# A change to a kernel

A Trainium2 kernel in raw Bass. Each change is traced through the code before it is run; then its result is given, and at the end why.

## The inputs

From the reference program:

~~~python
D_MODEL = 1024
BATCH = 1
SEQ = 256
DEPTH = 2
GRID_W = 64
CTX_LEN = 256
N_MIXERS = 2
RET_HEADS = 4
RET_QK_DIM = D_MODEL // RET_HEADS
RET_V_DIM = 2 * D_MODEL // RET_HEADS
RET_CHUNK = 128
NAT_HEAD_DIM = 32
NAT_HEADS = D_MODEL // NAT_HEAD_DIM
NAT_WIN_ROWS = 8
NAT_WIN_COLS = 16
MLP_HIDDEN = 4 * D_MODEL
ROPE_BASE = 10000.0
LN_EPS = 1e-5
DN_ALPHA = (2.0 * DEPTH) ** 0.25
DN_BETA = (8.0 * DEPTH) ** -0.25
N_RET_LAYERS = (DEPTH + 1) // 2
N_NAT_LAYERS = DEPTH // 2
PLE_DIM = 256
D_FF = 2752
M_HEADS = 4
M_HEAD_DIM = 256
M_WIDTH = M_HEADS * M_HEAD_DIM
M_CHUNK = 64
CONV_K = 4
A_Q_HEADS = 16
A_KV_HEADS = 4
A_HEAD_DIM = 64
A_GROUP = A_Q_HEADS // A_KV_HEADS
A_WIDTH = A_Q_HEADS * A_HEAD_DIM
A_KV_WIDTH = A_KV_HEADS * A_HEAD_DIM
WINDOW = 128
A_BLOCK = 128
EPS = 1e-6
N_IN = 4 * M_WIDTH + 2 * M_HEADS + A_WIDTH + 2 * A_KV_WIDTH + 2 * D_MODEL
_drawn_inputs = setup_inputs
def setup_inputs(seed=0):
    out = dict(first_inputs(seed))
    for name, value in second_inputs(seed + 1).items():
        if name != "x":
            out[name + "_2"] = value
    return out
def setup_inputs(seed=0):
    import zlib
    import numpy as np
    out = dict(_drawn_inputs(seed))
    spreads = {}
    factors = {'ada_b': 3.061,
     'nat_rpb': 8.0,
     'ffn1_norm_2': 3.969,
     'mix_norm_2': 3.4,
     'm_conv_b_2': 52.312,
     'm_igate_b_2': 200.0,
     'm_out_norm_2': 5.407,
     'a_q_norm_2': 8.0,
     'a_k_norm_2': 8.0,
     'a_sinks_2': 39.318,
     'ffn2_norm_2': 4.056,
     'ple_norm_2': 36.355}
    for name, (base, spread) in spreads.items():
        noise = np.random.default_rng([zlib.crc32(name.encode()), seed]).standard_normal(out[name].shape)
        drawn = base * np.exp(spread * noise) if base else spread * noise
        out[name] = jnp.asarray(drawn.astype(out[name].dtype))
    for name, factor in factors.items():
        out[name] = (out[name] * factor).astype(out[name].dtype)
    return out
~~~

## The kernel

This version passes the check below. Parts that the changes do not touch are left out, as marked.

~~~python
from contextlib import ExitStack
import numpy as np
import concourse.bass as bass
from concourse import mybir
F32 = mybir.dt.float32
F32R = mybir.dt.float32r
ALU = mybir.AluOpType
ACT = mybir.ActivationFunctionType
AX = mybir.AxisListType.X
P = 128
D = 1024
KT = D // P
T = 256
TT = T // P
BANK = 512
# ... lines 16 to 31 left out
MLP_CHUNKS = 4
# ... lines 33 to 35 left out
MH = 4
# ... lines 37 to 39 left out
AHD = 64
CONV_K = 4
BIG = -1e30
RING = 3
N_LAYER_DMAS = 14
BLOCK = 2048
O_QK, O_V, O_O, O_I, O_AQ, O_AK, O_GM, O_GA = 0, 2048, 3072, 4096, 4104, 5128, 5640, 6664
C_ID, C_ROPE, C_WIN, C_PAIR, C_HEAD, C_ABS, C_REL, C_MF, C_MB, C_TRI = 0, 128, 264, 328, 330, 334, 718, 1102, 1486, 1870
# ... lines 48 to 56 left out
def constants():
# ... lines 58 to 70 left out
    c[0:4, C_PAIR:C_PAIR + 2] = np.tile(np.eye(2), (2, 1))
# ... lines 72 to 83 left out
    def __init__(self, sem, name, loop, unit=1):
        self.sem, self.name, self.loop, self.unit = sem, name, loop, unit
        self.sent = self.taken = 0
    def up(self):
        self.sent += self.unit
        return self.unit
    def at(self, value):
        assert value > 0, self.name
        i, step = self.loop.get("i"), PER_LAYER.get(self.name, 0)
        return value if i is None or not step else i * step + value
    def now(self):
        return self.at(self.sent)
    def next(self, n=1):
        self.taken += n * self.unit
        return self.at(self.taken)
def build(nc, a, out, upto=99, counts=None):
    loop = {}
    with ExitStack() as ctx:
        def sb(name, shape, dt=F32):
            return ctx.enter_context(nc.sbuf_tensor(name, shape, dt))
        signals = {}
        def signal(name, unit=1):
            signals[name] = Signal(ctx.enter_context(nc.semaphore(name)), name, loop, unit)
            return signals[name]
        psum = ctx.enter_context(nc.psum_tensor("psum", [P, 8, BANK], F32))
        raw = sb("raw", [P, RING, BLOCK])
        wgt_hi = sb("wgt_hi", [P, RING, BLOCK], F32R)
        wgt_lo = sb("wgt_lo", [P, RING, BLOCK], F32R)
        X = sb("X", [P, 4, D])
        xh = sb("xh", [P, KT, 2 * T], F32R)
        xl = sb("xl", [P, KT, 2 * T], F32R)
        yh = sb("yh", [P, 4096], F32R)
        yl = sb("yl", [P, 4096], F32R)
        W = sb("W", [P, 13200])
# ... lines 118 to 133 stand in the diff
        act_part = signal("act_part")
        dve_part = signal("dve_part")
        act_own = signal("act_own")
        dve_own = signal("dve_own")
        pool_own = signal("pool_own")
        high_done = signal("high_done")
        split_done = signal("split_done")
        x_ready = signal("x_ready")
# ... lines 142 to 154 left out
        raw_in = [signal(f"raw_in{s}", 16) for s in range(RING)]
# ... lines 156 to 166 left out
        units = {}
        blocks, split_blocks = [], []
# ... lines 169 to 171 left out
        def open_unit(pe, key, owner):
            b = min((k for k in range(8) if not bank["last"][k] or "full" in units[bank["last"][k]]),
                    key=lambda k: units[bank["last"][k]]["full"] if bank["last"][k] else 0)
            if bank["last"][b]:
                last = units[bank["last"][b]]
                pe.wait_ge(freed[last["owner"]].sem, freed[last["owner"]].at(last["freed"]))
            assert key not in units, key
            units[key] = {"bank": b, "owner": owner}
            bank["last"][b] = key
            return psum[:, b, :]
        def close_unit(key, ins):
            u = units[key]
            owned[u["owner"]] += 1
# ... lines 185 to 191 stand in the diff
            return freed[units[key]["owner"]].at(units[key]["freed"])
        def filled(key):
            return psum_full.at(units[key]["full"])
# ... lines 195 to 209 stand in the diff
            split_blocks[s]["release"] = (weights_used, weights_used.sent) if key is None else (psum_full, units[key]["full"])
        def wblock(w, k0, kn, c0, cn):
            return lambda i: w[k0 * P:(k0 + kn) * P, c0:c0 + cn].rearrange("(k p) n -> p k n", p=P)
        def lblock(w, k0, kn, c0, cn):
            return lambda i: w[i][k0 * P:(k0 + kn) * P, c0:c0 + cn].rearrange("(k p) n -> p k n", p=P)
        def view(lo, a_, b_):
            return W[:, lo:lo + a_ * b_].rearrange("p (a b) -> p a b", a=a_)
        gate_b, ln_gb = view(0, 2, D), view(2048, 2, D)
        r_tab, r_strip = view(2048, 4, 384), view(3584, 2, 384)
# ... lines 219 to 225 stand in the diff
        n_prob, n_probT = view(10240, N_BUFS, 512), X[:, 2:4, :].rearrange("p a (b n) -> p (a b) n", n=512)
        nat_steps = [(qt, h) for h in range(NAT_HEADS) for qt in range(TT)]
        tri = W[:, 0:384]
        l_rows, sink, gbias = W[:, 12976:13104], W[:, 13104:13120], W[:, 13120:13128]
        l_p = view(640, TT, 256)
# ... lines 231 to 258 left out
        block = ctx.enter_context(nc.Block())
        start = {}
        @block.tensor
        def _(pe):
            def mm(o, l, r, start_, stop):
                return pe.matmul(o, l, r, start=start_, stop=stop, skip_group_check=True)
# ... lines 265 to 268 left out
            def transposes(key, owner, tiles):
                o = open_unit(pe, key, owner)
                at = 0
                for t in tiles:
                    n, m = t.shape
                    ins = pe.transpose(o[0:m, at:at + n], t, ident[0:n, 0:n])
                    at += n
                close_unit(key, ins)
            def tokens_by_features(name, kts, col0, ncols, tts, oh, ol, owner, mkblock, split_k=None, after=None, ready=None):
                split_k = split_k or [(k, min(4, kts - k)) for k in range(0, kts, 4)]
                for c in range(ncols // BANK):
                    outs = {}
                    for k0, kn_ in split_k:
                        wh, wl, n = take_block(pe, mkblock(k0, kn_, col0 + c * BANK, BANK))
# ... lines 283 to 299 left out
            def features_by_tokens(name, col0, ntiles, n_tok, owner, mkblock, base=0, after=None, ready=None):
                for g in range(ntiles // 2):
                    wh, wl, n = take_block(pe, mkblock(0, KT, col0 + g * 2 * P, 2 * P))
                    for j in range(2):
                        key = (name, base + 2 * g + j)
                        o = open_unit(pe, key, owner)
                        for kt in range(KT):
                            if ready and g == j == 0:
                                pe.wait_ge(out_of(ready(kt)), emptied(ready(kt)))
                            ins = mm3(o[:, 0:n_tok], wh[:, kt, j * P:(j + 1) * P], wl[:, kt, j * P:(j + 1) * P],
                                      xh[:, kt, 0:n_tok], xl[:, kt, 0:n_tok], kt == 0, kt == KT - 1)
                        close_unit(key, ins)
# ... lines 312 to 346 stand in the diff
                        o = open_unit(pe, key, "act")
                        for j in range(4):
                            col = mod[:, layer, part, 4 * c + j, s:s + 1]
                            ins = mm(o[:, j * P:(j + 1) * P], col.to_broadcast([P, P]), ident, True, True)
                        close_unit(key, ins)
# ... lines 352 to 355 left out
                                                  for kt in range(per * u, per * u + per) for tt in tts])
                return lambda kt: (name, kt // per)
# ... lines 358 to 398 stand in the diff
                    n = T if s < 2 else 2 * T
                    o = open_unit(pe, ("rs", h, s), "dve")
# ... lines 401 to 408 stand in the diff
                    if tt < 2:
                        pairs = [(s, rs[:, s, tt * P:(tt + 1) * P]) for s in range(4)]
# ... lines 411 to 421 left out
                tokens_by_features(("ry", h), 4, 0, D, range(4), hid(yh, 2 * T), hid(yl, 2 * T), "dve",
                                   lambda k0, kn_, c0, cn: wblock(a["ret_w_o"][0], 4 * h + k0, kn_, c0, cn),
                                   ready=lambda kt: ("ron", h, kt))
            gates(0, 5, 2)
            pe.wait_ge(x_ready.sem, x_ready.next(4))
            mlp(0, range(4), features_of("h0m", X, range(4)))
# ... lines 428 to 437 stand in the diff
                if qt == 0:
                    pe.wait_ge(q_ready.sem, q_ready.next())
                o = open_unit(pe, ("ns", n), "act")
                close_unit(("ns", n), mm(o, n_q[:, h % 2, qt * P:(qt + 1) * P], nk[:, h // 4, :], True, True))
# ... lines 442 to 472 left out
            pe.wait_ge(x_ready.sem, x_ready.next(2))
# ... lines 474 to 488 left out
            def feed_forward(n, ready):
                gate, up, down = (a[f"ffn{n}_w_{x}_2"] for x in ("gate", "up", "down"))
                for g in range(FF_GROUPS):
                    cn, at = (2 * P, P) if g < FF_GROUPS - 1 else (D_FF - 2 * P * g, P // 2)
                    outs = {}
                    for half, w in ((0, gate), (1, up)):
                        wh, wl, s = take_block(pe, lblock(w, 0, KT, g * 2 * P, cn))
# ... lines 496 to 511 left out
                def rows(k0, kn_, c0, cn):
# ... lines 513 to 518 left out
            def hybrid_layer():
# ... lines 520 to 523 left out
                wb = lambda *k: lblock(w, *k)
                ready = normed("mx")
                for g in range(8):
                    wh, wl, s = take_block(pe, wb(0, KT, O_QK + g * 2 * P, 2 * P))
# ... lines 528 to 536 left out
                wh, wl, s = take_block(pe, wb(0, KT, O_I, 2 * MH))
# ... lines 538 to 651 left out
                wh, wl, s = take_block(pe, lblock(a["ple_proj_w_2"], 0, 2, 0, D))
# ... lines 653 to 660 left out
            with pe.Fori(0, DEPTH) as i:
                loop["i"] = i
                pe.wait_ge(act_out.sem, act_out.at(owned["act"]))
                pe.wait_ge(dve_out.sem, dve_out.at(owned["dve"]))
# ... lines 665 to 669 left out
        def _(act):
            def act_(o, i, f=ACT.Copy, **k):
                return nc.scalar.activation(o, i, f, **k)
            def operand(key, dst, affine=()):
                act.wait_ge(psum_full.sem, filled(key))
                o = bank_of(key)
                for n, (c, sc, sh) in enumerate(affine):
                    ins = act_(o[:, c[0]:c[1]], o[:, c[0]:c[1]], ACT.Identity, scale=sc, bias=sh)
                if affine:
                    ins.then_inc(act_own.sem, act_own.up())
# ... lines 680 to 686 stand in the diff
                    if streams == 2:
                        operand((name, kt), xh[:, kt, :],
                                [((s * T, (s + 1) * T), m(1, s), m(0, s)) for s in range(2)])
                    elif kt % 2:
                        k0 = kt - 1
# ... lines 692 to 706 stand in the diff
                for s in range(streams):
                    for c in range(2):
                        act.wait_ge(psum_full.sem, filled(("gate", layer, part, s, c)))
                        o = bank_of(("gate", layer, part, s, c))
                        act_(gate_b[:, s, c * BANK:(c + 1) * BANK], o).then_inc(act_out.sem, act_out.up())
# ... lines 712 to 720 stand in the diff
                    act_(o, o, ACT.Relu).then_inc(act_own.sem, act_own.up())
                    act.wait_ge(act_own.sem, act_own.now())
                    act_(o, o, ACT.Square).then_inc(act_own.sem, act_own.up())
# ... lines 724 to 731 stand in the diff
                    src = a["nat_rpb"][0, h]
                    src = bass.AP(src.tensor, src.offset + (5 - rr) * NAT_BIAS_COLS + 15 - (GRID_W - 1),
                                  [[1, GRID_W], [NAT_BIAS_COLS, 6], [1, GRID_W]])
                    act.dma_start(dst, src).then_inc(bias_in[h % 2].sem, bias_in[h % 2].up())
            for r, x, n in ((0, a["c"], 8), (8, a["c_ctx"].unsqueeze(0), 8), (16, a["ada_b"][0:1], 48), (64, a["ada_b"][1:2], 48)):
                act.dma_start(W[r:r + n, 0:P], x.rearrange("a (r n) -> (a r) n", n=P)).then_inc(rows_in.sem, rows_in.up())
            act.dma_start(cst[:, :], a["consts"][:, 0:C_ABS]).then_inc(const_in.sem, const_in.up())
            act.dma_start(small[:, 0:8], a["ret_decay"].rearrange("a b h -> a (b h)").to_broadcast([P, 8])).then_inc(decay_in.sem, decay_in.up())
            act.dma_start(X[:, 0:TT, :], a["x"][0].rearrange("(t p) n -> p t n", p=P)).then_inc(x_in.sem, x_in.up())
            act.dma_start(X[:, TT:2 * TT, :], a["ctx"][0].rearrange("(t p) n -> p t n", p=P)).then_inc(x_in.sem, x_in.up())
# ... lines 742 to 753 stand in the diff
                    act.wait_ge(dve_part.sem, dve_part.next())
# ... lines 755 to 761 left out
                act_(r_exp[:, 3, :], r_tab[:, 1, :], ACT.Exp, scale=b_pos, bias=b256).then_inc(act_part.sem, act_part.up())
                for name, dst in (("rq", rq), ("rk", rk)):
                    for d in range(2):
# ... lines 765 to 768 left out
                        if prev in units:
                            act.wait_ge(out_of(prev), emptied(prev))
                        sw = r_swap[:, d, :]
# ... lines 772 to 782 stand in the diff
                if h == 0:
# ... lines 784 to 792 left out
            for t in range(KT):
                act.wait_ge(psum_full.sem, filled(("nq", t)))
                act_(rows_of(nq[:, t, :]), turned(bank_of(("nq", t))[:, 0:T]), scale=NAT_HD ** -0.5).then_inc(act_out.sem, act_out.up())
# ... lines 796 to 808 stand in the diff
                    qt, h = nat_steps[n]
                    c = 32 * qt + h
                    act.wait_ge(dve_part.sem, dve_part.next())
                    if n >= N_BUFS:
                        act.wait_ge(psum_full.sem, psum_full.at(units[("nt", n - N_BUFS)]["full"]))
                    o = psum[:, units[("ns", n)]["bank"], :]
                    act_(n_prob[:, n % N_BUFS, :], o, ACT.Exp, bias=small[:, 192 + c:193 + c],
                                      accum_out=small[:, 256 + c:257 + c]).then_inc(act_out.sem, act_out.up())
# ... lines 817 to 819 left out
                if 0 <= m < n_steps:
# ... lines 821 to 824 left out
                    act_(n_probT[:, m % N_BUFS, :], bank_of(("nt", m))).then_inc(act_out.sem, act_out.up())
                m = n - N_LAG
                if m >= 0 and m % 8 == 7:
                    kt = m // 8
                    act.wait_ge(psum_full.sem, filled(("no", kt)))
                    act_(rows_of(yh[:, kt * T:(kt + 1) * T]), turned(bank_of(("no", kt))[:, 0:T])).then_inc(act_part.sem, act_part.up())
# ... lines 831 to 836 left out
            def normed(name, col, final):
# ... lines 838 to 844 left out
                ins.then_inc(act_part.sem, act_part.up())
                for u in range(4):
# ... lines 847 to 850 left out
                    ins.then_inc(act_part.sem, act_part.up())
            def feed_forward(n):
                for t in range(FF_TILES):
# ... lines 854 to 857 left out
                    act_(f_sil[:, t % 2, :], o[:, 0:T], ACT.Silu).then_inc(act_part.sem, act_part.up())
            def hybrid_layer():
                act.wait_ge(psum_full.sem, filled(("lvec",)))
                act_(vt[:, 0:V_ROWS], bank_of(("lvec",))[:, 0:V_ROWS]).then_inc(act_out.sem, act_out.up())
# ... lines 862 to 922 left out
                for c in range(2):
                    for tt in range(TT):
                        act.wait_ge(psum_full.sem, filled(("ga", c, tt)))
                        act_(sig_g[:, tt, c * BANK:(c + 1) * BANK], bank_of(("ga", c, tt)), ACT.Sigmoid).then_inc(act_out.sem, act_out.up())
                for u in range(4):
                    act.wait_ge(psum_full.sem, filled(("qT", u)))
                    o = bank_of(("qT", u)).rearrange("p (j t) -> p j t", j=2)
                    act_(qT[:, 2 * u:2 * u + 2, :], o, scale=vt[:, V_AQ:V_AQ + 1]).then_inc(act_out.sem, act_out.up())
                for u in range(2):
                    act.wait_ge(psum_full.sem, filled(("kT", u)))
                    o = bank_of(("kT", u)).rearrange("p (j t) -> p j t", j=2)
                    act_(kT[:, 2 * u:2 * u + 2, :], o, scale=vt[:, V_AK:V_AK + 1]).then_inc(act_out.sem, act_out.up())
                for n in range(len(a_groups) + LAG):
                    if n < len(a_groups):
# ... lines 937 to 939 left out
                        if n >= A_BUFS:
                            act.wait_ge(psum_full.sem, psum_full.at(units[("at", n - A_BUFS)]["full"]))
# ... lines 942 to 948 left out
                        act_(es, es, ACT.Exp).then_inc(act_out.sem, act_out.up())
                    m = n - LAG
                    if m >= 0 and units[("at", m)]["owner"] == "act":
                        act.wait_ge(psum_full.sem, filled(("at", m)))
# ... lines 953 to 955 left out
                        act_(a_buf(a_probT, m), bank_of(("at", m))).then_inc(act_out.sem, act_out.up())
# ... lines 957 to 964 left out
                for c in range(2):
                    for tt in range(TT):
                        act.wait_ge(psum_full.sem, filled(("pg", c, tt)))
                        act_(sig_g[:, tt, c * BANK:(c + 1) * BANK], bank_of(("pg", c, tt)), ACT.Sigmoid).then_inc(act_out.sem, act_out.up())
# ... lines 969 to 975 left out
        def _(dve):
            v = nc.vector
            split = {"next": 0, "limit": start["split"]}
            def keep_up(key, ahead=2):
                u = units[key]
# ... lines 981 to 986 stand in the diff
                    if s - RING >= split["base"]:
                        sig, val = split_blocks[s - RING]["release"]
                        dve.wait_ge(sig.sem, sig.at(val))
                    r = raw[:, b["slot"], :size]
                    v.tensor_copy(wgt_hi[:, s % RING, :size], r).then_inc(high_done.sem, high_done.up())
                    dve.wait_ge(high_done.sem, high_done.now())
                    v.tensor_tensor(wgt_lo[:, s % RING, :size], r, wgt_hi[:, s % RING, :size], ALU.subtract).then_inc(split_done.sem, split_done.up())
            split["base"] = 0
            def low(key, dst_lo, dst_hi, ahead=2):
# ... lines 996 to 998 left out
                dve.wait_ge(act_part.sem, act_part.next())
                n = int(np.prod(dst_lo.shape[1:]))
                v.tensor_tensor(dst_lo, like(o[:, 0:n], dst_lo), dst_hi, ALU.subtract).then_inc(dve_out.sem, dve_out.up())
            def like(o, dst):
                return o if len(dst.shape) == 2 else o.rearrange("p (a b) -> p a b", a=dst.shape[1])
            def low_scaled(key, cols, lo, hi):
# ... lines 1005 to 1007 left out
                dve.wait_ge(act_part.sem, act_part.next())
                for j, c in enumerate(cols):
                    ins = v.scalar_tensor_tensor(out=lo(j), in0=o[:, j * T:(j + 1) * T], scalar=vt[:, c:c + 1],
                                                 in1=hi(j), op0=ALU.mult, op1=ALU.subtract)
                ins.then_inc(dve_out.sem, dve_out.up())
            def low_x(name, tts):
                for u in range(KT // (4 // len(tts))):
                    if len(tts) == 4:
# ... lines 1016 to 1030 stand in the diff
                ins.then_inc(dve_own.sem, dve_own.up())
                dve.wait_ge(dve_own.sem, dve_own.now())
            def add_gated(key, tt, c, gate, ahead=2):
                keep_up(key, ahead)
# ... lines 1035 to 1038 left out
                v.tensor_tensor(o, o, gate_b[:, s, c * BANK:(c + 1) * BANK], ALU.mult).then_inc(dve_own.sem, dve_own.up())
                dve.wait_ge(dve_own.sem, dve_own.now())
                x = X[:, tt, c * BANK:(c + 1) * BANK]
                v.tensor_tensor(x, o, x, ALU.add).then_inc(dve_out.sem, dve_out.up())
            def add_and_norm(tts, key, gate):
                stats = small[:, 32:32 + 12 * len(tts)].rearrange("p (t s) -> p t s", t=len(tts))
                for c in range(2):
                    for tt in tts:
                        add_gated(key(c, tt), tt, c, gate, 2 - 2 * c)
                        x, st, mv = X[:, tt, :], stats[:, tt, :], small[:, 80 + 2 * tt:82 + 2 * tt]
                        dve.wait_ge(dve_out.sem, dve_out.now())
                        v.bn_stats(st[:, 6 * c:6 * c + 6], X[:, tt, c * BANK:(c + 1) * BANK]).then_inc(dve_own.sem, dve_own.up())
# ... lines 1051 to 1055 left out
                        v.tensor_scalar(small[:, 88 + tt:89 + tt], mv[:, 1:2], LN_EPS, None, ALU.add).then_inc(var_ready.sem, var_ready.up())
                        if tt == tts[0]:
                            dve.wait_ge(ln_in.sem, ln_in.next(2))
                        v.scalar_tensor_tensor(out=x, in0=x, scalar=mv[:, 0:1], in1=ln_gb[:, 0, :],
                                               op0=ALU.subtract, op1=ALU.mult).then_inc(dve_own.sem, dve_own.up())
                        dve.wait_ge(dve_own.sem, dve_own.now())
                        dve.wait_ge(rstd_dve.sem, rstd_dve.next())
                        v.scalar_tensor_tensor(out=x, in0=x, scalar=small[:, 92 + tt:93 + tt], in1=ln_gb[:, 1, :],
                                               op0=ALU.mult, op1=ALU.add).then_inc(x_ready.sem, x_ready.up())
            def mlp(layer, tts):
                n = len(tts) * P
                for c in range(MLP_CHUNKS):
# ... lines 1068 to 1070 left out
                    if c == MLP_CHUNKS - 1:
                        add_and_norm(tts, lambda g, tt: (("down", layer, c), g, tt), gate)
                    else:
# ... lines 1074 to 1081 stand in the diff
            dve.wait_ge(act_part.sem, act_part.next())
            v.tensor_copy(vt[:, 0:112], o[:, 0:112]).then_inc(dve_out.sem, dve_out.up())
            dve.wait_ge(dve_out.sem, dve_out.now())
# ... lines 1085 to 1095 stand in the diff
            for h in range(RET_HEADS):
                dve.wait_ge(act_part.sem, act_part.next())
                v.tensor_tensor(r_exp[:, 0, :], r_exp[:, 0, :], r_tab[:, 2, :], ALU.mult)
                v.tensor_tensor(r_exp[:, 1, :], r_exp[:, 1, :], r_tab[:, 3, :], ALU.mult)
                v.tensor_tensor(r_exp[:, 2, :], r_exp[:, 2, :], r_exp[:, 3, :], ALU.add).then_inc(dve_own.sem, dve_own.up())
# ... lines 1101 to 1104 left out
                for name, dst in (("rq", rq), ("rk", rk)):
                    for d in range(2):
# ... lines 1107 to 1109 left out
                        dve.wait_ge(act_part.sem, act_part.next())
# ... lines 1111 to 1121 left out
                        v.tensor_tensor(lat, lat, sw, ALU.add).then_inc(dve_out.sem, dve_out.up())
                for s in range(4):
# ... lines 1124 to 1128 left out
                    strip = r_strip[:, 0 if s < 2 else 1, lo:lo + T]
                    ins = v.tensor_tensor(rs[:, s, :], o[:, 0:T], strip, ALU.mult)
# ... lines 1131 to 1137 stand in the diff
                    dve.wait_ge(psum_full.sem, filled(("ro", h, tt)))
                    o = bank_of(("ro", h, tt))
# ... lines 1140 to 1146 left out
                v.tensor_scalar(small[:, 88:92], mv.rearrange("p (t s) -> p t s", s=2)[:, :, 1], LN_EPS, None, ALU.add).then_inc(var_ready.sem, var_ready.up())
# ... lines 1148 to 1154 left out
                for tt in range(4):
                    dve.wait_ge(out_of((("rg", h), 0, tt)), emptied((("rg", h), 0, tt)))
                    o = psum[:, units[("ro", h, tt)]["bank"], :]
                    v.tensor_tensor(rg[:, tt, :], o, rg[:, tt, :], ALU.mult).then_inc(dve_out.sem, dve_out.up())
# ... lines 1159 to 1169 left out
            prescale(range(4))
            v.memset(small[:, 321:322], 0.0).then_inc(tab_free.sem, tab_free.up())
# ... lines 1172 to 1179 stand in the diff
                if this:
                    qt, h = nat_steps[n]
                    keep_up(("ns", n))
# ... lines 1183 to 1188 left out
                    v.tensor_tensor(rows4(o[:, 0:T]), rows4(o[:, 0:T]), b, ALU.add).then_inc(dve_own.sem, dve_own.up())
# ... lines 1190 to 1209 left out
                if m >= 0 and m % 8 == 7:
# ... lines 1211 to 1213 left out
                    dve.wait_ge(act_part.sem, act_part.next())
                    v.tensor_tensor(rows_of(yl[:, kt * T:(kt + 1) * T]), turned(bank_of(("no", kt))[:, 0:T]),
                                    rows_of(yh[:, kt * T:(kt + 1) * T]), ALU.subtract).then_inc(dve_out.sem, dve_out.up())
# ... lines 1217 to 1227 left out
            def normed(name, col, last=None):
                if last:
                    keep_up(last, 1)
                dve.wait_ge(act_part.sem, act_part.next())
                v.tensor_tensor(small[:, 84:86], small[:, 80:82], small[:, 82:84], ALU.add).then_inc(dve_own.sem, dve_own.up())
                dve.wait_ge(dve_own.sem, dve_own.now())
                v.tensor_scalar(small[:, 84:86], small[:, 84:86], 1.0 / D, EPS, ALU.mult, ALU.add).then_inc(var_ready.sem, var_ready.up())
# ... lines 1235 to 1264 left out
            def hybrid_layer():
# ... lines 1266 to 1369 left out
                for name in (("aq", 0), ("aq", 1), ("ak", 0)):
                    for tt in range(TT):
# ... lines 1372 to 1383 left out
                        if name[0] == "aq":
                            dst = qn[:, tt, name[1] * BANK:(name[1] + 1) * BANK].rearrange("p (h d) -> p h d", d=AHD)
                            v.tensor_tensor(dst, x, r, ALU.mult).then_inc(dve_out.sem, dve_out.up())
                        else:
                            dst = kn[:, tt, :].rearrange("p (h b d) -> p h b d", b=2, d=AHD)
# ... lines 1389 to 1392 left out
                for n in range(len(a_groups) + N_LAG):
# ... lines 1394 to 1414 left out
                        dve.wait_ge(psum_full.sem, filled(("at", m)))
# ... lines 1416 to 1418 left out
                        v.tensor_copy(a_buf(a_probT, m), bank_of(("at", m))).then_inc(dve_out.sem, dve_out.up())
                    done = n - N_LAG
                    if done >= 0:
# ... lines 1422 to 1424 left out
                        if m % per == per - 1:
# ... lines 1426 to 1436 left out
                            dst = U[:, qt, u * BANK:(u + 1) * BANK].rearrange("p (h d) -> p h d", h=8)
# ... lines 1438 to 1477 left out
        def _(pool):
# ... lines 1479 to 1489 left out
            def load_vectors(layer):
                rows = [(V_FFN1, "ffn1_norm_2"), (V_MIX, "mix_norm_2"), (V_CW, "m_conv_w_2"), (V_CB, "m_conv_b_2"),
# ... lines 1492 to 1496 left out
                for r, name in ((V_AQ, "a_q_norm_2"), (V_AK, "a_k_norm_2")):
                    for c in (0, AHD):
                        pool.dma_start(l_rows[r:r + 1, c:c + AHD], a[name][layer].unsqueeze(0)).then_inc(lay_in.sem, lay_in.up())
                pool.dma_start(sink, a["a_sinks_2"][layer].unsqueeze(0).to_broadcast([P, AH])).then_inc(lay_in.sem, lay_in.up())
                pool.dma_start(gbias[:, 0:MH], a["m_igate_b_2"][layer].unsqueeze(0).to_broadcast([P, MH])).then_inc(lay_in.sem, lay_in.up())
                pool.dma_start(gbias[:, MH:2 * MH], a["m_fgate_b_2"][layer].unsqueeze(0).to_broadcast([P, MH])).then_inc(lay_in.sem, lay_in.up())
# ... lines 1503 to 1512 left out
            for h in range(NAT_HEADS):
                if h >= 2:
                    pool.wait_ge(psum_full.sem, filled(("ns", 2 * (h - 2) + 1)))
                g.tensor_scalar(n_q[:, h % 2, :], nq[:, h // 4, :], cst[:, C_HEAD + h % 4:C_HEAD + h % 4 + 1], None, ALU.mult).then_inc(q_ready.sem, q_ready.up())
# ... lines 1517 to 1519 left out
                g.tensor_tensor(b, b, win, ALU.add).then_inc(bias_ready.sem, bias_ready.up())
# ... lines 1521 to 1546 left out
        def _(sp):
            def load(n):
                b = blocks[n]
                if n >= RING:
# ... lines 1551 to 1557 stand in the diff
            if upto >= 1:
                assert all(blocks[start["blocks"] - 1 - k]["release"][0] is split_done for k in range(RING))
# ... lines 1560 to 1565 left out
                sp.wait_ge(dve_out.sem, end)
                sp.wait_ge(lay_in.sem, 16 * N_LAYER_DMAS * (1 + DEPTH))
            else:
                sp.wait_ge(x_ready.sem, x_ready.sent)
# ... lines 1570 to 1592 left out
~~~

## The check

Each version is built for the chip and then run in the instruction-level simulator with its race detector on. The run must end, and the outputs must be finite and agree with the reference within bounds. A version can fail by a data race, a semaphore race, a deadlock, NaN or inf, wrong values, a read of memory that it has not written, or a refusal by the build. The simulator fills memory that was never written with NaN and refuses most reads of bytes that still belong to an earlier tile. The race detector takes semaphore waits and drains, with what follows from them, as order. Queue order serves between TensorE's matmuls and transposes, except in the row-tile case below; on another engine it does not order a compute instruction's write after an earlier compute instruction's read, whatever the distance. It also counts as data races, when nothing orders them, two engines on one PSUM bank and 32-partition quadrant, reads included; two matmuls from different row tiles of one tiling mode into one bank and quadrant; and two Pool instructions in which different Q7 cores both read or both write the same 16 partitions, the cores being counted from each operand's start partition. A wait on an engine's compute instruction covers its earlier compute instructions. Most reads of SBUF or PSUM bytes last written under another tensor's name are refused, padding included.

## Change 1, to the kernel above

~~~diff
--- before.py
+++ after.py
@@ -118,16 +118,13 @@
         cst = sb("cst", [P, C_ABS])
         vt = sb("vt", [P, P])
         mod = sb("mod", [P, DEPTH, 6, KT, 2])
-        silc = sb("silc", [P, KT, 2])
-        sil4 = sb("sil4", [P, KT, 4], F32R)
+        silc = sb("silc", [P, 48])
         small = sb("small", [P, 352])
         yh_pad, yl_pad = xh[0:P // 2, 5, T:2 * T], xl[0:P // 2, 5, T:2 * T]
         ident = cst[:, C_ID:C_ID + P]
-        pair_sum = cst[0:4, C_PAIR:C_PAIR + 2]
         U = X[:, 2:4, :]
         psum_full = signal("psum_full")
         weights_used = signal("weights_used")
-        rows_used = signal("rows_used")
         values_done = signal("values_done")
         act_out = signal("act_out")
         dve_out = signal("dve_out")
@@ -185,7 +182,7 @@
             u["freed"] = owned[u["owner"]]
             ins.then_inc(psum_full.sem, psum_full.up())
             u["full"] = psum_full.sent
-            u["need"] = len(split_blocks)
+            u["need"], u["taken"] = len(split_blocks), len(blocks)
         def out_of(key):
             return freed[units[key]["owner"]].sem
         def emptied(key):
@@ -195,15 +192,23 @@
         def bank_of(key):
             return psum[:, units[key]["bank"], :]
         def take_block(pe, source):
+            s, block = len(split_blocks), fetch(source)
+            block["release"] = (split_done, s + 1)
+            split_blocks.append({"block": block, "release": None})
+            view = lambda t: t[:, s % RING, :block["size"]].rearrange("p (a b) -> p a b", a=block["shape"][1])
+            pe.wait_ge(split_done.sem, split_done.at(s + 1))
+            return view(wgt_hi), view(wgt_lo), s
+        def fetch(source):
             n, shape = len(blocks), source(0).shape
             slot = n % RING
             raw_in[slot].sent += 16
-            blocks.append({"index": n, "source": source, "shape": shape, "size": shape[1] * shape[2], "slot": slot,
-                           "landed": raw_in[slot].sent, "release": (split_done, n + 1)})
-            split_blocks.append({"block": blocks[n], "release": None})
-            view = lambda t: t[:, slot, :blocks[n]["size"]].rearrange("p (a b) -> p a b", a=shape[1])
-            pe.wait_ge(split_done.sem, split_done.at(n + 1))
-            return view(wgt_hi), view(wgt_lo), n
+            blocks.append({"index": n, "source": source, "shape": shape, "size": int(np.prod(shape[1:])), "slot": slot,
+                           "landed": raw_in[slot].sent, "release": None})
+            return blocks[n]
+        def take_raw(pe, source):
+            block = fetch(source)
+            pe.wait_ge(raw_in[block["slot"]].sem, raw_in[block["slot"]].at(block["landed"]))
+            return raw[:, block["slot"], :block["size"]], block
         def release(s, ins=None, key=None):
             if key is None:
                 ins.then_inc(weights_used.sem, weights_used.up())
@@ -219,7 +224,9 @@
         rq, rk = view(4352, 2, 2 * T), view(5376, 2, 2 * T)
         rv, rg, rs = view(6400, 4, RET_V), view(8448, 4, RET_V), view(10496, 6, T)
         r_exp, r_swap = view(10496, 4, 384), view(12032, 2, T)
-        mod_rows = [W[0:4, 12544:12544 + BANK], W[0:4, 10240:10240 + BANK]]
+        mod_rows = [W[:, 12544:12544 + BANK], W[:, 10240:10240 + BANK]]
+        ada_pair = (1, 2, 2, None)
+        ada_at = ([(0, 1, 2), (3, 4, 5), (6, 7)], [(0,), (1,), (2, 3)], [(4,), (5,), (6, 7)], [()] * 3)
         nq, nk, nv = view(0, KT, T), view(2048, KT, 2 * T), view(6144, 4, D)
         n_bias = view(12288, 2, 384)
         n_q = view(11776, 2, T)
@@ -312,35 +319,25 @@
                     release(n, key=key)
                     if after:
                         after(g)
-            def modulation(layer, part, n):
-                c, half = n // 2, n % 2
-                wh, wl, s = take_block(pe, wblock(a["ada_w"][layer], 4 * half, 4, part * D + c * BANK, BANK))
-                key = ("modr", layer, part, c)
-                o = open_unit(pe, key, "act") if half == 0 else bank_of(key)
-                for k in range(4):
-                    kt = 4 * half + k
-                    mm(o[0:4, :], sil4[:, kt, :], wh[:, k, :], kt == 0, False)
-                    ins = mm(o[0:4, :], sil4[:, kt, :], wl[:, k, :], False, kt == KT - 1)
-                if half == 0:
-                    release(s, ins)
+            def modulation(layer, pair, kt):
+                r, block = take_raw(pe, lambda i: a["ada_w"][layer][kt * P:(kt + 1) * P, pair * 2 * D:(pair + 1) * 2 * D])
+                key = ("ada", layer, pair)
+                o = open_unit(pe, key, "act") if kt == 0 else bank_of(key)
+                streams = silc[:, 2 * kt:2 * kt + 32]
+                for j in range(4):
+                    ins = mm(o[32 * j:32 * j + 32, :], streams, r[:, j * BANK:(j + 1) * BANK], kt == 0, kt == KT - 1)
+                if kt < KT - 1:
+                    ins.then_inc(weights_used.sem, weights_used.up())
+                    block["release"] = (weights_used, weights_used.sent)
                 else:
                     close_unit(key, ins)
-                    release(s, key=key)
-                if n == 2:
-                    modulation_columns(layer, part, 0)
-            def modulation_columns(layer, part, c=1):
-                row, key = ("modr", layer, part, c), ("mod", layer, part)
-                pe.wait_ge(out_of(row), emptied(row))
-                o = open_unit(pe, key, "dve") if c == 0 else bank_of(key)
-                for j in range(4):
-                    kt = 4 * c + j
-                    ins = mm(o[:, 2 * kt:2 * kt + 2], mod_rows[layer][:, j * P:(j + 1) * P], pair_sum, True, True)
-                if c == 0:
-                    ins.then_inc(rows_used.sem, rows_used.up())
-                else:
-                    close_unit(key, ins)
+                    block["release"] = (psum_full, units[key]["full"])
+            def modulation_columns(layer, pair):
+                rows = ("ada", layer, pair)
+                pe.wait_ge(out_of(rows), emptied(rows))
+                transposes(("mod", layer, pair), "dve", [mod_rows[layer][:, m * P:(m + 1) * P] for m in range(4)])
             def gates(layer, part, streams):
-                pe.wait_ge(out_of(("mod", layer, part)), emptied(("mod", layer, part)))
+                pe.wait_ge(out_of(("mod", layer, part // 2)), emptied(("mod", layer, part // 2)))
                 for s in range(streams):
                     for c in range(2):
                         key = ("gate", layer, part, s, c)
@@ -358,41 +355,40 @@
             def mlp(layer, tts, ready):
                 n_tok = len(tts) * P
                 for c in range(MLP_CHUNKS):
-                    in_up = {1: 0, 3: 1} if layer == 0 else {}
-                    in_down = {0: 2, 1: 3} if layer == 0 else {}
+                    k0 = 4 * (c % 2)
+                    in_up = {1: k0, 3: k0 + 1} if layer == 0 else {}
+                    in_down = {0: k0 + 2, 1: k0 + 3} if layer == 0 else {}
                     features_by_tokens(("up", layer), c * D, KT, n_tok, "dve",
                                        lambda *k: wblock(a["mlp_w1"][layer], *k), base=c * KT,
-                                       after=lambda b: b in in_up and modulation(1, c, in_up[b]),
+                                       after=lambda b: b in in_up and modulation(1, c // 2, in_up[b]),
                                        ready=ready if c == 0 else None)
                     tokens_by_features(("down", layer, c), KT, 0, D, tts, hid(yh, n_tok), hid(yl, n_tok), "dve",
                                        lambda k0, kn_, c0, cn: wblock(a["mlp_w2"][layer], c * KT + k0, kn_, c0, cn),
-                                       after=lambda b: b in in_down and modulation(1, c, in_down[b]),
+                                       after=lambda b: b in in_down and modulation(1, c // 2, in_down[b]),
                                        ready=lambda kt: (("up", layer), c * KT + kt))
-                    if layer == 0:
-                        modulation_columns(1, c)
+                    if layer == 0 and c % 2:
+                        modulation_columns(1, c // 2)
             pe.wait_ge(const_in.sem, const_in.at(16))
             pe.wait_ge(rows_in.sem, rows_in.at(16 * 4))
             transposes(("vec",), "dve", [W[0:112, 0:P]])
             pe.wait_ge(act_part.sem, act_part.at(1))
             pe.wait_ge(out_of(("vec",)), emptied(("vec",)))
-            pe.wait_ge(x_ready.sem, x_ready.next())
-            for n in range(4):
-                modulation(0, 0, n)
-            for n in range(4):
-                modulation(0, 1, n)
-                if n == 0:
-                    modulation_columns(0, 0)
-            modulation_columns(0, 1)
+            for kt in range(KT):
+                modulation(0, 0, kt)
+            modulation_columns(0, 0)
             pe.wait_ge(x_in.sem, x_in.at(32))
             ready = features_of("h0", X, range(4))
             wb = lambda *k: wblock(a["ret_w_in"][0], *k)
             for h in range(RET_HEADS):
                 features_by_tokens(("rq", h), h * T, 2, 2 * T, "dve", wb, ready=ready if h == 0 else None)
-                modulation(0, 2 + h, 0)
+                for kt in ada_at[h][0]:
+                    modulation(0, ada_pair[h], kt)
                 features_by_tokens(("rk", h), D + h * T, 2, 2 * T, "dve", wb)
-                modulation(0, 2 + h, 1)
+                for kt in ada_at[h][1]:
+                    modulation(0, ada_pair[h], kt)
                 tokens_by_features(("rv", h), KT, 2 * D + h * RET_V, RET_V, range(4), x_op(xh), x_op(xl), "act", wb)
-                modulation(0, 2 + h, 2)
+                for kt in ada_at[h][2]:
+                    modulation(0, ada_pair[h], kt)
                 pe.wait_ge(out_of((("rk", h), 1)), emptied((("rk", h), 1)))
                 pe.wait_ge(out_of((("rv", h), 0, 3)), emptied((("rv", h), 0, 3)))
                 for s in range(4):
@@ -401,8 +397,8 @@
                     for d in range(2):
                         ins = mm(o[:, 0:n], rk[:, d, s * P:(s + 1) * P], rq[:, d, 0:n], d == 0, d == 1)
                     close_unit(("rs", h, s), ins)
-                modulation(0, 2 + h, 3)
-                modulation_columns(0, 2 + h)
+                if h in (0, 2):
+                    modulation_columns(0, ada_pair[h])
                 pe.wait_ge(out_of(("rs", h, 3)), emptied(("rs", h, 3)))
                 for tt in range(4):
                     o = open_unit(pe, ("ro", h, tt), "dve")
@@ -428,10 +424,10 @@
             pe.wait_ge(x_ready.sem, x_ready.next(4))
             wb = lambda *k: wblock(a["nat_w_in"][0], *k)
             features_by_tokens("nq", 0, KT, T, "act", wb, ready=features_of("h1", X, range(4)))
-            features_by_tokens("nk", D, KT, 2 * T, "act", wb, after=lambda b: modulation(1, 4, b))
+            features_by_tokens("nk", D, KT, 2 * T, "act", wb, after=lambda b: modulation(1, 2, b))
             tokens_by_features("nv", KT, 2 * D, D, range(4), x_op(xh), x_op(xl), "act", wb,
-                               after=lambda b: (modulation(1, 5, b), b == 0 and modulation_columns(1, 4)))
-            modulation_columns(1, 5)
+                               after=lambda b: modulation(1, 2, 4 + b))
+            modulation_columns(1, 2)
             pe.wait_ge(out_of(("nv", 1, 3)), emptied(("nv", 1, 3)))
             def nat_scores(n):
                 qt, h = nat_steps[n]
@@ -680,7 +676,7 @@
                     act.wait_ge(act_own.sem, act_own.now())
                 act_(dst, o[:, 0:int(np.prod(dst.shape[1:]))]).then_inc(act_part.sem, act_part.up())
             def operand_x(name, layer, part, streams):
-                dve_owner = ("mod", layer, part + 1)
+                dve_owner = ("mod", layer, (part + 1) // 2)
                 act.wait_ge(out_of(dve_owner), emptied(dve_owner))
                 for kt in range(KT):
                     m = lambda j, s: mod[:, layer, part + j, kt, s:s + 1]
@@ -692,15 +688,12 @@
                         operand((name, kt // 2), xh[:, k0:k0 + 2, 0:T],
                                 [((j * T, (j + 1) * T), mod[:, layer, part + 1, k0 + j, 0:1],
                                   mod[:, layer, part, k0 + j, 0:1]) for j in range(2)])
-            def mod_row(layer, part, c):
-                act.wait_ge(psum_full.sem, filled(("modr", layer, part, c)))
-                before = ("mod", *divmod(6 * layer + part - 1, 6))
-                if c == 1:
-                    act.wait_ge(rows_used.sem, rows_used.next())
-                elif before in units:
+            def mod_row(layer, pair):
+                act.wait_ge(psum_full.sem, filled(("ada", layer, pair)))
+                before = ("mod", *divmod(3 * layer + pair - 1, 3))
+                if before in units:
                     act.wait_ge(psum_full.sem, filled(before))
-                o = bank_of(("modr", layer, part, c))
-                act_(mod_rows[layer], o[0:4, :]).then_inc(act_out.sem, act_out.up())
+                act_(mod_rows[layer], bank_of(("ada", layer, pair))).then_inc(act_out.sem, act_out.up())
             def gates(layer, part, streams, used=None):
                 if used:
                     act.wait_ge(out_of(used), emptied(used))
@@ -712,9 +705,8 @@
             def mlp(layer, tts):
                 n = len(tts) * P
                 for t in range(MLP_CHUNKS * KT):
-                    if layer == 0 and t and t % KT == 0:
-                        mod_row(1, t // KT - 1, 0)
-                        mod_row(1, t // KT - 1, 1)
+                    if layer == 0 and t == 2 * KT:
+                        mod_row(1, 0)
                     kt = t % KT
                     act.wait_ge(psum_full.sem, filled((("up", layer), t)))
                     o = bank_of((("up", layer), t))[:, 0:n]
@@ -724,8 +716,7 @@
                     act.wait_ge(act_own.sem, act_own.now())
                     act_(yh[:, kt * n:(kt + 1) * n], o).then_inc(act_part.sem, act_part.up())
                 if layer == 0:
-                    mod_row(1, MLP_CHUNKS - 1, 0)
-                    mod_row(1, MLP_CHUNKS - 1, 1)
+                    mod_row(1, 1)
             def load_bias(h):
                 for rr in range(2):
                     dst = n_bias[rr * GRID_W:(rr + 1) * GRID_W, h % 2, :].rearrange("p (e k) -> p e k", k=GRID_W)
@@ -742,12 +733,10 @@
             act.dma_start(r_tab, a["consts"][:, C_ABS:C_ABS + 1536].rearrange("p (a b) -> p a b", a=4)).then_inc(tab_in.sem, tab_in.up())
             act.wait_ge(psum_full.sem, filled(("vec",)))
             o = bank_of(("vec",))
-            act_(silc[:, :, :], o[:, 0:16].rearrange("p (s k) -> p k s", s=2), ACT.Silu).then_inc(act_part.sem, act_part.up())
+            act_(silc[:, 0:2 * KT].rearrange("p (k s) -> p k s", s=2), o[:, 0:16].rearrange("p (s k) -> p k s", s=2), ACT.Silu).then_inc(act_part.sem, act_part.up())
             act.wait_ge(decay_in.sem, decay_in.at(16))
             act_(small[:, 8:16], small[:, 0:8], ACT.Exp).then_inc(act_part.sem, act_part.up())
-            for part in range(2):
-                for c in range(2):
-                    mod_row(0, part, c)
+            mod_row(0, 0)
             operand_x("h0", 0, 0, 2)
             for h in range(RET_HEADS):
                 if h == 0:
@@ -772,11 +761,11 @@
                         act_(sw[0:64, :], o[64:128, 0:T])
                         act_(sw[64:128, :], o[0:64, 0:T])
                         act_(dst[:, d, T:2 * T], o[:, T:2 * T]).then_inc(act_part.sem, act_part.up())
-                mod_row(0, 2 + h, 0)
                 for tt in range(4):
                     act.wait_ge(psum_full.sem, filled((("rv", h), 0, tt)))
                     act_(rv[:, tt, :], bank_of((("rv", h), 0, tt))).then_inc(act_out.sem, act_out.up())
-                mod_row(0, 2 + h, 1)
+                if h in (0, 2):
+                    mod_row(0, ada_pair[h])
                 for tt in range(4):
                     act.wait_ge(psum_full.sem, filled((("rg", h), 0, tt)))
                     act_(rg[:, tt, :], bank_of((("rg", h), 0, tt)), ACT.Silu).then_inc(act_out.sem, act_out.up())
@@ -796,13 +785,11 @@
             for t in range(KT):
                 act.wait_ge(psum_full.sem, filled(("nk", t)))
                 act_(nk[:, t, :], bank_of(("nk", t))).then_inc(act_out.sem, act_out.up())
-                if t % 4 == 3:
-                    mod_row(1, 4, t // 4)
             for c in range(2):
                 for tt in range(4):
                     act.wait_ge(psum_full.sem, filled(("nv", c, tt)))
                     act_(nv[:, tt, c * BANK:(c + 1) * BANK], bank_of(("nv", c, tt))).then_inc(act_out.sem, act_out.up())
-                mod_row(1, 5, c)
+            mod_row(1, 2)
             n_steps = len(nat_steps)
             for n in range(n_steps + N_LAG):
                 if n < n_steps:
@@ -981,6 +968,8 @@
                 while split["next"] < min(u["need"] + ahead, split["limit"]):
                     s = split["next"]
                     b = split_blocks[s]["block"]
+                    if b["index"] >= u["taken"] + RING:
+                        break
                     split["next"] += 1
                     size = b["size"]
                     dve.wait_ge(raw_in[b["slot"]].sem, raw_in[b["slot"]].at(b["landed"]))
@@ -1016,15 +1005,19 @@
                         low((name, u), xl[:, u, :], xh[:, u, :], 1)
                     else:
                         low((name, u), xl[:, 2 * u:2 * u + 2, 0:T], xh[:, 2 * u:2 * u + 2, 0:T], 1)
-            def modulation(layer, part):
-                keep_up(("mod", layer, part), 1)
-                dve.wait_ge(psum_full.sem, filled(("mod", layer, part)))
-                o = bank_of(("mod", layer, part))
-                c = 16 + 48 * layer + 8 * part
-                bias = vt[:, c:c + 8].unsqueeze(2).to_broadcast([P, KT, 2])
-                v.scalar_tensor_tensor(
-                    out=mod[:, layer, part], in0=o[:, 0:16].rearrange("p (k s) -> p k s", s=2),
-                    scalar=1.0 if part in (1, 4) else 0.0, in1=bias, op0=ALU.add, op1=ALU.add).then_inc(dve_out.sem, dve_out.up())
+            def modulation(layer, pair):
+                keep_up(("mod", layer, pair), 1)
+                dve.wait_ge(psum_full.sem, filled(("mod", layer, pair)))
+                o = bank_of(("mod", layer, pair)).rearrange("p (m j r) -> p j m r", m=4, j=4)
+                for q in range(2):
+                    part = 2 * pair + q
+                    c = 16 + 48 * layer + 8 * part
+                    for j in range(2):
+                        bias = vt[:, c + 4 * j:c + 4 * j + 4].unsqueeze(2).to_broadcast([P, 4, 2])
+                        ins = v.scalar_tensor_tensor(
+                            out=mod[:, layer, part, 4 * j:4 * j + 4, :], in0=o[:, 2 * q + j, :, 0:2],
+                            scalar=1.0 if part in (1, 4) else 0.0, in1=bias, op0=ALU.add, op1=ALU.add)
+                ins.then_inc(dve_out.sem, dve_out.up())
             def prescale(tts):
                 for tt in tts:
                     ins = v.tensor_scalar(X[:, tt, :], X[:, tt, :], ALPHA, None, ALU.mult)
@@ -1074,8 +1067,9 @@
                         for g in range(2):
                             for tt in tts:
                                 add_gated((("down", layer, c), g, tt), tt, g, gate)
-                    if layer == 0:
-                        modulation(1, c)
+                    if layer == 0 and c % 2:
+                        modulation(1, c // 2)
+            v.memset(silc[:, 2 * KT:48], 0.0)
             keep_up(("vec",))
             dve.wait_ge(psum_full.sem, filled(("vec",)))
             o = bank_of(("vec",))
@@ -1085,11 +1079,7 @@
             dve.wait_ge(act_part.sem, act_part.next())
             v.tensor_scalar(small[:, 16:24], small[:, 8:16], -1.0, None, ALU.mult)
             v.tensor_scalar(small[:, 24:32], small[:, 8:16], -256.0, None, ALU.mult).then_inc(dve_part.sem, dve_part.up())
-            v.tensor_copy(sil4[:, :, 0:2], silc[:, :, :]).then_inc(dve_own.sem, dve_own.up())
-            dve.wait_ge(dve_own.sem, dve_own.now())
-            v.tensor_tensor(sil4[:, :, 2:4], silc[:, :, :], sil4[:, :, 0:2], ALU.subtract).then_inc(x_ready.sem, x_ready.up())
             modulation(0, 0)
-            modulation(0, 1)
             low_x("h0", range(4))
             prescale(range(4))
             rows4 = lambda t: t.rearrange("p (a b) -> p a b", a=ROWS)
@@ -1131,7 +1121,8 @@
                     if s >= 2:
                         ins = v.tensor_tensor(rs[:, s + 2, :], o[:, T:2 * T], r_strip[:, 0, lo:lo + T], ALU.mult)
                     ins.then_inc(dve_out.sem, dve_out.up())
-                modulation(0, 2 + h)
+                if h in (0, 2):
+                    modulation(0, ada_pair[h])
                 st, mv = small[:, 32:56], small[:, 80:88]
                 for tt in range(4):
                     keep_up(("ro", h, tt))
@@ -1172,8 +1163,7 @@
             mlp(0, range(4))
             low_x("h1", range(4))
             prescale(range(2))
-            modulation(1, 4)
-            modulation(1, 5)
+            modulation(1, 2)
             n_steps = len(nat_steps)
             for n in range(n_steps + N_LAG + 1):
                 this, before = n < n_steps, 1 <= n <= n_steps
@@ -1551,7 +1541,9 @@
                     sig, val = blocks[n - RING]["release"]
                     sp.wait_ge(sig.sem, sig.at(val))
                 i = loop.get("i")
-                dst = raw[:, b["slot"], :b["size"]].rearrange("p (a b) -> p a b", a=b["shape"][1])
+                dst = raw[:, b["slot"], :b["size"]]
+                if len(b["shape"]) == 3:
+                    dst = dst.rearrange("p (a b) -> p a b", a=b["shape"][1])
                 sp.dma_start(dst, b["source"](0 if i is None else i)).then_inc(raw_in[b["slot"]].sem, 16)
             for n in range(start.get("blocks", len(blocks))):
                 load(n)
~~~

### Trace

1. Hunks in order.
- Tiles: `silc` becomes [P, 48]; `sil4`, `pair_sum` and `rows_used` go.
- `close_unit` also records `taken`, the number of raw blocks taken.
- `take_block` splits into `fetch` (slot n % 3) and a split index s; `take_raw` lets TensorE read `raw` directly.
- `mod_rows` widens from 4 to 128 partitions; `ada_pair` and `ada_at` are new.
- TensorE: `modulation(layer, pair, kt)` accumulates eight k-tiles into one bank, four 32-partition strips; `modulation_columns` becomes four transposes; `gates` waits on pair part // 2.
- TensorE call sites change in `mlp`, the prelude, the four retention heads and nk/nv.
- ScalarE: one `mod_row` per pair, moved. VectorE: `keep_up` may break; `modulation` is per pair; a memset covers the tail of `silc`.
- SP: `load` accepts 2-D blocks.

2. Is every column of `streams = silc[:, 2 * kt:2 * kt + 32]` written? At kt=0 it reads 0..31, at kt=7 14..45, inside 48. Columns 0..15 come from the Silu, awaited by `act_part.at(1)`. Columns 16..47 come from the memset, which precedes the `vec` copy on VectorE; TensorE waits for `emptied(("vec",))`, and a wait on a compute instruction covers the engine's earlier compute instructions. Covered.

3. Is the strip matmul legal? Stationary [128, 32] and moving [128, 512] are both F32, and the output starts at 32j in one 2 KiB bank. The Trainium skill's page on TensorE allows column tiles at 0/32/64/96. `kt == 0` sets the start flag per strip, and the PSUM page clears written-bits only over the written quadrants, so strip j=1 does not disturb j=0. All strips share one row tile. Rows 2..31 of a strip hold products with other k-tiles' columns or with the memset's columns: finite and unused.

4. Does the unpacking match? Strip j, row r, column m·128+p holds feature 512j+128m+p. After the transposes it lies at column 128m+32j+r. The view `"p (m j r) -> p j m r"` at `[:, 2 * q + j, :, 0:2]` gives feature 1024q+512j+128m+p, so part 2·pair+q and k-tile 4j+m. That is the destination `4 * j:4 * j + 4`, and the bias slice agrees.

5. Can loads and splits wedge? The block total is unchanged: 12·4 = 48 before, 6·8 = 48 now. Splits fall by 48, a multiple of RING. For a split with s < need, index < taken, so the new `break` only drops look-ahead. Load n waits for block n−3: a split release that TensorE already waited for, or an earlier raw matmul. No cycle here.

6. Does the wider `mod_rows` collide? `mod_rows[0]` is 12544..13055 and `r_swap` ends at 12543. `n_bias` (12288..13055) belongs to a later stage, though its first issue stands in omitted lines. `mod_rows[1]` is 10240..10751; `n_prob` starts there, but its first Exp follows ns 0, issued after the last transposes. Overwrites between pairs are held by `filled(before)`; for (0,0) the key (-1,2) does not exist, so nothing is waited for.

7. Does the close order match the order of ScalarE frees? Heads 0 and 2 close `ada` after rv and before rg; ScalarE does four rv, then `mod_row`, then rg. In `mlp`, pair 0 closes in down c=1 and ScalarE takes it at t == 16. nk supplies k-tiles 0..3; nv supplies `4 + b`. The old code needed `modulation(1, 5, b)` up to n=3 to close its unit, so b runs 0..3 and k-tile 7 closes the pair. Orders agree.

8. How many banks does an unfinished `ada` unit hold back? `open_unit` skips a bank whose last unit lacks "full". For head 0, `ada_at[0]` is (0,1,2),(3,4,5),(6,7): open and close happen in the same head, before rs. For head 1, `ada_at[1]` is (0,),(1,),(2,3): kt=0 opens ("ada", 0, 2), and kt=7 comes only with `ada_at[2]`'s (6,7). So one bank stays held from head 1's rq to head 2's rv, all through head 1's ro and rg.

9. What is needed in that stretch? TensorE opens `("ro", h, tt)` for four tt, owner "dve". VectorE frees each only in the later loop: `dve.wait_ge(out_of((("rg", h), 0, tt)), emptied((("rg", h), 0, tt)))`, then `v.tensor_tensor(rg[:, tt, :], o, rg[:, tt, :], ALU.mult).then_inc(dve_out.sem, ...)`, where `o` is the ro bank. So ro's four banks cannot be freed before rg is evacuated, because they are still read then.

10. How many rg units are open at once? The rg call is in omitted lines, but its place is bounded: the listing from rq to ro shows none, so it follows ro. Its keys (("rg", h), 0, tt) are those of `tokens_by_features` with one 512-column chunk. The default `split_k` for kts=8 is (0,4),(4,4), and a 2048-element block fits only four k-tiles of 512 columns. Each unit therefore spans two blocks, with its output kept in `outs`; four token tiles keep four units open before the first closes.

11. Count for head 1: ro 4 + rg 4 = 8, plus `ada` 1 = 9, against 8 banks. In the earlier code all modulation units of a head were closed before ro, which made exactly 8. Now three rg units take the three spare banks. For the fourth, the `min` sees only ro banks, closed but not freed, and emits `pe.wait_ge(freed[last["owner"]].sem, ...)` on ro (1, 0), the one with the smallest "full".

12. Can that wait be met? VectorE increments for ro (1,0) only after rg (1,0) is emptied. ScalarE's Silu waits for `filled((("rg", 1), 0, 0))`. TensorE fills that only after its second block, which is queued behind the wait. The cycle TensorE → VectorE → ScalarE → TensorE is closed, and no schedule avoids it. Could VectorE free ro sooner? The product reads the bank after the rg wait, so an earlier increment would be wrong; one free per unit is counted.

13. Remaining places. The `mlp` holds: the up and down banks that TensorE needs while the pair is open are freed without a wait on it, so seven suffice. nv uses four plus one. `gates(0, 5, 2)` reads pair 2, finished in head 2. `operand_x` for part 3 waits on pair 2, which follows pair 1 on VectorE.

14. Weighing: arithmetic, layout and races close. The held bank in head 1 leaves seven for a phase that needs eight, and is met on every run. The omitted rg call is the one uncertainty; its keys and block size leave little room. The forecast is a hang in head 1 of retention.

Verdict before the run: it deadlocks (chance of passing: 8 in 100).

### Result

The version deadlocked.

~~~text
DeadlockException: Deadlock detected!
simulate(): machine quiescent with 60 timeline(s) still parked — deadlock:
  core 0 I-12515: parked on SemWait { wait: SyncWait { sync_type: semaphore, id: 100, ant_name: Some("psum_full"), wait_mode: sem_ge_imm, wait_value: Some(66), wait_reg: None }, receive_overhead_ns: 8 }
  core 0 I-14889: parked on SemWait { wait: SyncWait { sync_type: semaphore, id: 101, ant_name: Some("weights_used"), wait_mode: sem_ge_imm, wait_value: Some(22), wait_reg: None }, receive_overhead_ns: 7 }
[cut]
~~~

## Trying a fix

Steps 8 to 12 found it. By recount, `weights_used` 22 is the release of head 1's first rg block, which follows the unopened fourth rg unit. `psum_full` 66 is likely ScalarE's wait behind it; the message is cut. Pair 2 must open and close before ro.

~~~diff
--- before.py
+++ after.py
@@ -227,5 +227,5 @@
         mod_rows = [W[:, 12544:12544 + BANK], W[:, 10240:10240 + BANK]]
         ada_pair = (1, 2, 2, None)
-        ada_at = ([(0, 1, 2), (3, 4, 5), (6, 7)], [(0,), (1,), (2, 3)], [(4,), (5,), (6, 7)], [()] * 3)
+        ada_at = ([(0, 1, 2), (3, 4, 5), (6, 7)], [()] * 3, [(0, 1, 2), (3, 4, 5), (6, 7)], [()] * 3)
         nq, nk, nv = view(0, KT, T), view(2048, KT, 2 * T), view(6144, 4, D)
         n_bias = view(12288, 2, 384)
~~~

Head 1 then opens no `ada` unit, so ro and rg have all eight banks. Head 2 repeats head 0's schedule, with pair 2 closed before rs and its row copied after rv. Raw and split totals stay 48 and slot phases persist. `keep_up` meets the same spacing as in head 0. The remaining risk is a race or a wrong value in later stages that the hang hid, chiefly around the wider `mod_rows`; it looks small. Chance of passing: 79 in 100.

The patched version passed the check.

The run confirms that the version ends within bounds without the held bank; it was not run on a chip. The patch cures the fault and gives up spreading pair 2's k-tiles over head 1. The forecast's "Raw and split totals stay 48" is false: 48 counts only the raw blocks of the `ada` weights, which are no longer split, while all other blocks still are. Both readings of the message, the recount of `weights_used` 22 and "likely ScalarE's wait", rest on left-out lines, among them the rg call and the releases in `tokens_by_features`. TensorE's own wait on the ro bank is not in the printed part of the message.

## Why change 1 failed

Units that are open, or closed and not yet freed, must never need more than eight banks at once when the frees wait on a unit that is still open or not yet opened. This follows from `open_unit`, which skips a bank whose last unit has no "full". Before the change, each head closed its modulation units before ro, so ro and rg had all eight. Unmet semaphore waits would hang a chip too (not run).

The trace in hindsight. Steps 8 to 12 decided it, and they hold. Step 10 rested on the left-out rg call and bounded it from its keys, `split_k` and the 2048-element block; the message and the patched version's pass support it. The doubts closed in steps 2 to 7 and 13, on layout, strips, block releases and `mlp`, concern lines that stand unchanged in the patched version, so the simulator accepts them; that says nothing about a chip.

To carry over. When an accumulation in PSUM is spread over other work, count the banks held at each phase between its open and its close, including units that stay open together across split blocks and banks freed only after a later unit is evacuated.
